# A change to a kernel

A Trainium2 kernel in raw Bass. Each change is traced through the code before it is run; then its result is given, and at the end why.

## The inputs

From the reference program:

~~~python
D_MODEL = 1024
BATCH = 1
SEQ = 512
DEPTH = 2
DEC_BATCH = 1
DEC_SEQ = 64
PAST_LEN = 512
CHUNK = 64
NORM_EPS = 1e-6
GLA_HEADS = 4
GLA_DV = D_MODEL // 2 // GLA_HEADS
GLA_DK = GLA_DV // 2
GLA_K = GLA_HEADS * GLA_DK
GLA_V = GLA_HEADS * GLA_DV
GLA_LR = 16
GLA_GATE_NORMALIZER = 16.0
RWKV_N = 64
RWKV_C = D_MODEL // 2
RWKV_HEADS = RWKV_C // RWKV_N
RWKV_W_LR = 64
RWKV_A_LR = 64
RWKV_G_LR = 128
RWKV_GN_EPS = 64e-5
GLA_COLS = 2 * GLA_K + 2 * GLA_V + GLA_LR
RWKV_COLS = 3 * RWKV_C + RWKV_W_LR + RWKV_A_LR + RWKV_G_LR
IN_COLS = GLA_COLS + RWKV_COLS
MIX_WIDTH = GLA_V + RWKV_C
D_FF = 2816
CONV_W = 3
kernel_name = 'hymba_gla_rwkv7_convffn_stream_step'
_drawn_inputs = setup_inputs
def setup_inputs(seed: int = 0) -> dict:
    key = jax.random.key(seed)
    ks = jax.random.split(key, 30)
    f32 = jnp.float32
    def nrm(k, shape, s):
        return jax.random.normal(k, shape, f32) * s
    return {
        'x_prompt': nrm(ks[0], (BATCH, SEQ, D_MODEL), 1.0),
        'x_sample': nrm(ks[1], (DEC_BATCH, DEC_SEQ, D_MODEL), 1.0),
        'state_gla': nrm(ks[2], (DEPTH, DEC_BATCH, GLA_HEADS, GLA_DK, GLA_DV), 0.1),
        'state_rwkv': nrm(ks[3], (DEPTH, DEC_BATCH, RWKV_HEADS, RWKV_N, RWKV_N), 0.1),
        'state_rwkv_shift': nrm(ks[4], (DEPTH, DEC_BATCH, RWKV_COLS), 1.0),
        'cache_ffn_conv': nrm(ks[5], (DEPTH, DEC_BATCH, CONV_W - 1, D_FF), 1.0),
        'norm_mix': 1.0 + nrm(ks[6], (DEPTH, D_MODEL), 0.02),
        'w_in': nrm(ks[7], (DEPTH, D_MODEL, IN_COLS), D_MODEL ** -0.5),
        'gla_gate_w2': nrm(ks[8], (DEPTH, GLA_LR, GLA_K), GLA_LR ** -0.5),
        'gla_gate_b': nrm(ks[9], (DEPTH, GLA_K), 0.1),
        'gla_norm_w': 1.0 + nrm(ks[10], (DEPTH, GLA_DV), 0.02),
        'rwkv_mu': jax.random.uniform(ks[11], (DEPTH, RWKV_COLS), f32),
        'rwkv_w0': nrm(ks[12], (DEPTH, RWKV_C), 0.5),
        'rwkv_w2': nrm(ks[13], (DEPTH, RWKV_W_LR, RWKV_C), 0.1),
        'rwkv_a0': nrm(ks[14], (DEPTH, RWKV_C), 0.1),
        'rwkv_a2': nrm(ks[15], (DEPTH, RWKV_A_LR, RWKV_C), 0.1),
        'rwkv_g2': nrm(ks[16], (DEPTH, RWKV_G_LR, RWKV_C), RWKV_G_LR ** -0.5),
        'rwkv_k_k': 0.85 + nrm(ks[17], (DEPTH, RWKV_C), 0.05),
        'rwkv_k_a': 1.0 + nrm(ks[18], (DEPTH, RWKV_C), 0.05),
        'rwkv_r_k': nrm(ks[19], (DEPTH, RWKV_HEADS, RWKV_N), 0.1),
        'rwkv_ln_w': 1.0 + nrm(ks[20], (DEPTH, RWKV_C), 0.02),
        'rwkv_ln_b': nrm(ks[21], (DEPTH, RWKV_C), 0.01),
        'w_out': nrm(ks[22], (DEPTH, MIX_WIDTH, D_MODEL), MIX_WIDTH ** -0.5),
        'norm_ffn': 1.0 + nrm(ks[23], (DEPTH, D_MODEL), 0.02),
        'ffn_w_up': nrm(ks[24], (DEPTH, D_MODEL, 2 * D_FF), D_MODEL ** -0.5),
        'ffn_conv_w': nrm(ks[25], (DEPTH, CONV_W, D_FF), CONV_W ** -0.5),
        'ffn_conv_b': nrm(ks[26], (DEPTH, D_FF), 0.01),
        'ffn_w_down': nrm(ks[27], (DEPTH, D_FF, D_MODEL), D_FF ** -0.5),
        'norm_final': 1.0 + nrm(ks[28], (D_MODEL,), 0.02),
    }
def setup_inputs(seed=0):
    import zlib
    import numpy as np
    out = dict(_drawn_inputs(seed))
    spreads = {}
    factors = {'gla_norm_w': 4.079,
     'rwkv_k_k': 14.052,
     'rwkv_ln_w': 5.299,
     'rwkv_ln_b': 21.455,
     'ffn_conv_b': 6.909,
     'norm_final': 7.498}
    for name, (base, spread) in spreads.items():
        noise = np.random.default_rng([zlib.crc32(name.encode()), seed]).standard_normal(out[name].shape)
        drawn = base * np.exp(spread * noise) if base else spread * noise
        out[name] = __import__('jax').numpy.asarray(drawn.astype(out[name].dtype))
    for name, factor in factors.items():
        out[name] = (out[name] * factor).astype(out[name].dtype)
    return out
~~~

## The kernel

This version passes the check below. Parts that the changes do not touch are left out, as marked.

~~~python
from contextlib import ExitStack
import concourse.bass as bass
from concourse import mybir
F32 = mybir.dt.float32
F32R = mybir.dt.float32r
BF16 = mybir.dt.bfloat16
ALU = mybir.AluOpType
ACT = mybir.ActivationFunctionType
P = 128
D = 1024
SEQ = 512
DEC = 64
DEPTH = 2
TOK = SEQ + DEC
C = 64
HT = TOK // 2
NCH = TOK // C
KT = D // P
# ... lines 19 to 21 left out
RC, RN = 512, 64
NP = RC // P
GLA_COLS = 2 * GK + 2 * GV + 16
RWKV_COLS = 3 * RC + 256
RT = RWKV_COLS // P
GT = (2 * GK + 2 * GV) // P
# ... lines 28 to 31 left out
FT = F // P // HALVES
# ... lines 33 to 50 left out
PAIRS = dict(rwkv=0, gla=RT // 2, out=RT // 2 + GT // 2, ffn=RT // 2 + GT // 2 + KT // 2)
# ... lines 52 to 56 left out
GROUPS = [(0, 1), (1, 2), (3, 2), (5, 2), (7, 2)]
# ... lines 58 to 69 left out
          "qe0", "ke0", "el0", "bv2", "qe1", "ke1", "el1", "bv3"]
F_DV = ["pad", "l0", "l1", "c1", "c2", "h0", "h1", "hl"]
def turn(s, l, pair):
    return l * PAIRS_OF_LAYER + pair
PE_F = ["gram", "tok", "L1A", "L1B", "L2A", "L2B", "L3A", "L3B", "L4A", "L4B", "L5A", "L5B"]
# ... lines 75 to 83 stand in the diff
PE_Y = ["ymean", "yvar"]
AC_Y = ["ysq", "yln", "yex"]
DV_C = ["yc"]
DV_Y = ["yn0", "yn1", "yn2", "yn3"]
PO_Y = ["yb", "y"]
AC_O = ["osq", "oln", "oex"]
O_AT = {0: 0, 2: 1, 4: 2, 6: 3, 7: 4}
Y_AT = {2: 0, 4: 1, 6: 2, 7: 3}
N_Y = len(Y_AT)
# ... lines 93 to 99 stand in the diff
            w_out, norm_ffn, ffn_w_up, ffn_conv_w, ffn_conv_b, ffn_w_down, norm_final,
            y_prompt, y_sample, gla_p, rwkv_p, shift_p, conv_p, gla_s, rwkv_s, shift_s, conv_s):
    with ExitStack() as ctx:
        def sb(name, shape, dt=F32, scope=ctx):
            return scope.enter_context(nc.sbuf_tensor(name, shape, dt))
        def sem(name):
            return ctx.enter_context(nc.semaphore(name))
# ... lines 107 to 137 left out
        whi = [sb(f"whi{s}", [P, FT * P], F32R) for s in range(2)]
        wlo = [sb(f"wlo{s}", [P, FT * P], F32R) for s in range(2)]
        Tall = sb("Tall", [P, NP, 580])
        T = [Tall[:, i, :] for i in range(4)]
        BV = Tall[:, :, 0:TOK]
# ... lines 143 to 161 left out
        EK = [cut([P, 2, 2, 2, P]) for _ in range(2)]
# ... lines 163 to 165 left out
        Z, Z1, W, U = (cut([P, NP, C]) for _ in range(4))
        Sraw = W
        Zc, Yc = (cut([P, NP, C]) for _ in range(2))
        St = cut([P, NP, C])
# ... lines 170 to 172 left out
        SQ = cut([P, 2, NP * 2 * C])
# ... lines 174 to 183 left out
        with ExitStack() as s2:
            sb("under_mh", [P, 4, TOK], scope=s2)
            mh = sb("mh", [P, KT, TOK], F32R, s2)
            sb("under_ml", [P, 2, TOK], scope=s2)
            ml = sb("ml", [P, KT, TOK], F32R, s2)
# ... lines 189 to 191 left out
        RW = sb("RW", [P, RT + 2 * NP, TOK])
        R, KK, KA = RW[:, 0:RT], RW[:, RT:RT + NP], RW[:, RT + NP:RT + 2 * NP]
        cum = sb("cum", [P, NP, NCH * CP])
        G = sb("G", [P, GT, TOK])
        cg = sb("cg", [P, 2, NCH * CP])
        gate = cum[:, :, 0:TOK]
        SgO = R[:, 12, 0:2 * GDV].rearrange("p (a b) -> p a b", b=GDV)
        StT = R[:, 12, 2 * GDV:2 * GDV + NP * C].rearrange("p (a b) -> p a b", b=C)
        PS = [ctx.enter_context(nc.psum_tensor(f"ps{i}", [P, 1024], F32)) for i in range(4)]
        def bank(b):
            return PS[b // 2][:, 512 * (b % 2):512 * (b % 2) + 512]
        gr = [bank(0), bank(1)]
        tk = [bank(2), bank(3)]
        zb, gb, pb = bank(4), bank(6), bank(7)
        out_banks = PS[2].rearrange("p (q n) -> p q n", q=2)
        nsum = PS[2]
        def acc(t):
            return t.rearrange("p (b t) -> p b t", t=512)[:, :, 0:HT]
        def by_half(ap):
            return ap.rearrange("p (b t) -> p b t", t=HT)
        def by_pair(t):
            return t.rearrange("p (x q) t -> p x q t", x=2)
        def from_rows(at):
            return out_banks[:, :, at:at + 2 * C].rearrange("p q (x t) -> p x q t", x=2)
        def pair3(ap, n=C):
            return ap.rearrange("p (a b) -> p a b", b=n)
# ... lines 218 to 231 left out
        w_lo = [sem(f"w_lo{s}") for s in range(2)]
# ... lines 233 to 247 left out
        r_scaled, r_own, r_pad, r_out = sem("r_scaled"), sem("r_own"), sem("r_pad"), sem("r_out")
        silu_done = sem("silu_done")
        pre_pe = sem("pre_pe")
        pre_act = sem("pre_act")
        pre_dve = sem("pre_dve")
# ... lines 253 to 259 stand in the diff
        pe_o, ac_o, dv_o, po_o = sem("pe_o"), sem("ac_o"), sem("dv_o"), sem("po_o")
        mo_hi, mo_lo, my_hi, my_lo = sem("mo_hi"), sem("mo_lo"), sem("my_hi"), sem("my_lo")
        up_pad = sem("up_pad")
        f_dve, f_cv, f_gelu, f_hi = sem("f_dve"), sem("f_cv"), sem("f_gelu"), sem("f_hi")
        kept = sem("kept")
# ... lines 265 to 272 left out
        def nth(order, n, name):
            return n * len(order) + order.index(name) + 1
# ... lines 275 to 282 left out
        def _(sp):
            def load(s, k, dst, src):
                sp.wait_ge(w_lo[s], k)
# ... lines 286 to 387 left out
        def _(po):
# ... lines 389 to 414 left out
            def masks(hp):
# ... lines 416 to 424 left out
                for m, step, sign in ((m_bd, -1, 1), (m_be, 1, -1)):
                    own = m[h, :]
# ... lines 427 to 440 left out
            for l in range(0, DEPTH):
# ... lines 442 to 455 left out
                def group(g):
                    c0, w = GROUPS[g][0] * C, GROUPS[g][1] * C
                    return l * len(GROUPS) + g, slice(c0, c0 + w)
# ... lines 459 to 487 left out
        def _(pe):
# ... lines 489 to 495 left out
            def passes(s, hi, lo, kt, kts):
                wh = whi[s][:, kt * P:(kt + 1) * P]
                wl = wlo[s][:, kt * P:(kt + 1) * P]
                for lhsT, rhs, a, z in ((wh, hi[:, kt], kt == 0, False), (wh, lo[:, kt], False, False),
                                        (wl, hi[:, kt], False, kt == kts - 1)):
                    mm = both(PS[s], lhsT, rhs, a, z)
                return mm
# ... lines 503 to 537 left out
            for l in range(0, DEPTH):
# ... lines 539 to 603 left out
                for t in range(0, GT):
                    dense(t % 2, turn(t % 2, l, PAIRS["gla"] + t // 2), xh, xl, KT)
                    if t in (2, 5, 8, 10):
# ... lines 607 to 609 left out
                        wide(PS[2], mean64[:, :], G[:, 8 + p]).then_inc(pre_pe, 1)
                    if t in (4, 6, 9, 11):
# ... lines 612 to 617 left out
                        wide(PS[3], g2[:, p * P:(p + 1) * P], R[:, 13]).then_inc(pre_pe, 1)
# ... lines 619 to 629 left out
                def front(sem_, order, j, name):
                    pe.wait_ge(sem_, nth(order, l * NCH + j, name))
                back = glas = front
# ... lines 633 to 686 left out
                def carried(i):
# ... lines 688 to 691 left out
                    else:
                        back(dv_b, DV_B, i - 1, "St")
                    for X in range(2):
                        for hp, q, p, own, tok_half in all_four(X):
                            mm = e.matmul(gr[hp][tok_half, X * C:(X + 1) * C], KK[own, p, cc], St[own, p, :],
                                          start=True, stop=True)
                    mm.then_inc(pe_b, 1)
                def carried_y(i):
# ... lines 700 to 706 stand in the diff
                    mm.then_inc(pe_b, 1)
                def solve_z(i):
                    front(ac_f, AC_F, i, "tok")
# ... lines 710 to 716 stand in the diff
                                          start=True, stop=True)
                    mm.then_inc(pe_b, 2 if i == 1 else 1)
                def solve_z1(i):
                    back(dv_b, DV_B, i, "Z")
                    front(dv_f, DV_F, i, "L5B")
                    for n, hp, X, o in solved(zb[:, 256:512]):
                        for h in HEADS:
                            mm = e.matmul(o[h], Tf[i % 2][h, n, :], Z[h, n, :], start=True, stop=True)
                    mm.then_inc(pe_b, 2 if i == 1 else 1)
                def solve_z2(i):
# ... lines 727 to 730 left out
                    mm.then_inc(pe_b, 1)
                def solve_u(i):
                    back(dv_b, DV_B, i, "W")
                    for n, hp, X, o in solved(zb[:, 256:512]):
                        for h in HEADS:
                            mm = e.matmul(o[h], Tf[i % 2][h, n, :], W[h, n, :], start=True, stop=True)
                    mm.then_inc(pe_b, 1)
                def outputs(i):
                    back(ac_b, AC_B, i, "U")
                    for X in range(2):
                        for hp, q, p, own, tok_half in all_four(X):
# ... lines 742 to 749 stand in the diff
                            e.matmul(out_banks[own, q, at:at + C], tok[i % 2][tok_half, X, 1, hp, :],
                                     tok[i % 2][tok_half, X, 2, hp, :], start=True, stop=False)
                        for hp, q, p, own, tok_half in all_four(X):
                            mm = e.matmul(out_banks[own, q, at:at + C], tok[i % 2][tok_half, X, 0, hp, :],
                                          U[tok_half, 2 * hp + X, :], start=False, stop=True)
                    mm.then_inc(pe_b, 1)
# ... lines 756 to 771 left out
                def gla_tokens(j):
                    cc = bass.ds(j * C, C)
                    glas(dv_g, DV_G, j, "scm")
                    for q, hp, h in gla_heads():
                        e.matmul(gb[h, q * GDV:(q + 1) * GDV], G[:, 4 + 2 * q + hp, cc], ident[:, :], start=True, stop=True)
                    for q, hp, h in gla_heads():
                        mm = e.matmul(gb[h, 256 + q * C:256 + (q + 1) * C], G[h, 2 + q, cc], ident2[h, :],
                                      start=True, stop=True)
                    mm.then_inc(pe_g, 1)
                def gla_out(j):
# ... lines 782 to 788 stand in the diff
                        pe.wait_ge(states_loaded, (l + 1) * 64)
                    for q in range(2):
                        for hp, h in enumerate(HEADS):
                            mm = e.matmul((zb, gb)[hp][:, q * C:(q + 1) * C], gtok[h, q * GDV:(q + 1) * GDV], scm[h, q, :],
                                          start=True, stop=j == 1)
                        if j != 1:
                            for hp, h in enumerate(HEADS):
                                mm = e.matmul((zb, gb)[hp][:, q * C:(q + 1) * C], Sg[h, q, :], G[h, q, cc],
                                              start=False, stop=True)
                    mm.then_inc(pe_g, 1)
                def gla_state(j):
                    glas(ac_g, AC_G, j, "oO")
                    for q in range(2):
                        o = gb[:, q * GDV:(q + 1) * GDV]
                        for h in HEADS:
                            mm = e.matmul(o[h], gtok[h, 256 + q * C:256 + (q + 1) * C], gtok[h, q * GDV:(q + 1) * GDV],
                                          start=True, stop=True)
                    mm.then_inc(pe_g, 1)
                def group_columns(g):
                    c0, w = GROUPS[g][0] * C, GROUPS[g][1] * C
                    return slice(c0, c0 + w), NP * w
# ... lines 810 to 816 stand in the diff
                        pe.wait_ge(ac_o, nth(AC_O, l * len(GROUPS), "oln"))
                    e.matmul(pb[:, 0:n], mean64[:, :], R[:, 0:4, cc], start=True, stop=True).then_inc(pe_y, 1)
                def post_squares_o(g):
                    m = l * len(GROUPS) + g
                    cc, n = group_columns(g)
                    pe.wait_ge(ac_o, nth(AC_O, m, "osq"))
                    if g == len(GROUPS) - 1:
                        pe.wait_ge(ac_y, nth(AC_Y, l * N_Y + g - 1, "yln"))
                    elif g > 0:
                        pe.wait_ge(dv_c, nth(DV_C, l * N_Y + g - 1, "yc"))
                    e.matmul(pb[:, 0:n], mean128[:, :], SQ[:, 1, 0:n], start=True, stop=True).then_inc(pe_o, 1)
                def post_squares_y(g):
                    m = l * N_Y + g
                    cc, n = group_columns(g)
                    pe.wait_ge(ac_y, nth(AC_Y, m, "ysq"))
                    if g + 1 < N_Y:
                        pe.wait_ge(ac_o, nth(AC_O, l * len(GROUPS) + g + 1, "oln"))
                    e.matmul(pb[:, 0:n], mean64[:, :], SQ[:, 0, 0:n], start=True, stop=True).then_inc(pe_y, 1)
                def chunk_mean(i, out, src):
                    return e.matmul(pair3(out), mean64[:, :], src, start=True, stop=True).then_inc(pe_e, 1)
                def ending(sem_, order, name):
                    pe.wait_ge(sem_, nth(order, l, name))
# ... lines 839 to 841 left out
                for i in range(-1, LAST):
                    j = i + 1
                    po_, py = O_AT.get(i), Y_AT.get(i)
# ... lines 845 to 884 left out
                    if py is not None and i < LAST - 1:
                        post_squares_y(py)
                    gla_out(j)
                    level(j, 0, 4)
                    level(j, 1, 4)
                    if i == LAST - 1:
                        post_squares_o(po_)
# ... lines 892 to 935 stand in the diff
                for h in range(HALVES):
                    for it in range(0, FT):
                        for s in range(2):
                            first = h == 0 and it == 0 and s == 0
                            dense(s, turn(s, l, PAIRS["ffn"] + h * FFN_PAIRS + it), xh, xl, KT,
# ... lines 941 to 975 left out
        def _(ac):
            e = nc.scalar
            def norm(c):
# ... lines 979 to 982 left out
                e.activation(nrs[:, :], nrs[:, :], ACT.Exp, scale=-0.5).then_inc(n_rs, 1)
            def split(s, k, width=KT * P):
                ac.wait_ge(w_loaded[s], 16 * k + 16)
                e.activation(whi[s][:, 0:width], raw[s][:, 0:width], ACT.Copy).then_inc(w_hi[s], 1)
# ... lines 987 to 990 left out
            def scaled_hi(c, k):
                e.activation(xh[:, k, :], x[:, k, :], ACT.Copy, scale=gain(c, k)).then_inc(n_hi, 1)
# ... lines 993 to 996 left out
            def added(l, pair, c, width, after, rows=False):
                for k in range(KT):
                    s, it = k % 2, k // 2
                    own = turn(s, l, pair + it)
                    ac.wait_ge(tile_done[s], own + 1)
# ... lines 1002 to 1004 left out
                    if c is not None:
                        ac.wait_ge(psum_free[s], own + 1)
                        if c < 2 * DEPTH:
                            scaled_hi(c, k)
                        else:
                            square(c, k)
                            e.activation(xg[:, k, :], x[:, k, :], ACT.Copy, scale=gain(c, k)).then_inc(n_t, 1)
# ... lines 1012 to 1045 left out
            for l in range(0, DEPTH):
# ... lines 1047 to 1050 left out
                def mine(name):
                    ac.wait_ge(pre_act, pre(PRE_AC, l, name))
# ... lines 1053 to 1145 left out
                def step(sem_, order, j, name):
                    ac.wait_ge(sem_, nth(order, l * NCH + j, name))
# ... lines 1148 to 1167 left out
                def copy_back(i, name, dst, src):
                    step(pe_b, PE_B, i, name)
                    e.activation(dst, pair3(src), ACT.Copy).then_inc(ac_b, 3 if i == 1 and name == "Z1" else 1)
                def group(g):
                    c0, w = GROUPS[g][0] * C, GROUPS[g][1] * C
                    return l * len(GROUPS) + g, slice(c0, c0 + w), w
# ... lines 1174 to 1184 left out
                def square_y(g):
                    m, cc, w = group_y(g)
                    ac.wait_ge(dv_c, nth(DV_C, m, "yc"))
                    if g > 0:
                        ac.wait_ge(dv_y, nth(DV_Y, m - 1, "yn3"))
                    e.activation(SQ[:, 0, 0:NP * w].rearrange("p (a t) -> p a t", t=w), R[:, 0:4, cc], ACT.Square)\
                     .then_inc(ac_y, 1)
                def log_o(g):
                    m, cc, w = group(g)
                    ac.wait_ge(pe_o, m + 1)
                    e.activation(SQ[:, 1, 0:NP * w], pb[:, 0:NP * w], ACT.Ln, bias=scal[:, 0:1]).then_inc(ac_o, 1)
                def log_y(g):
                    m, cc, w = group_y(g)
                    ac.wait_ge(pe_y, nth(PE_Y, m, "yvar"))
                    e.activation(SQ[:, 0, 0:NP * w], pb[:, 0:NP * w], ACT.Ln, bias=scal[:, 2:3]).then_inc(ac_y, 1)
                def rstd_o(g):
                    m, cc, w = group(g)
                    ac.wait_ge(ac_o, nth(AC_O, m, "oln"))
                    e.activation(SQ[:, 1, 0:NP * w], SQ[:, 1, 0:NP * w], ACT.Exp, scale=-0.5).then_inc(ac_o, 1)
                def rstd_y(g):
                    m, cc, w = group_y(g)
                    ac.wait_ge(ac_y, nth(AC_Y, m, "yln"))
                    e.activation(SQ[:, 0, 0:NP * w], SQ[:, 0, 0:NP * w], ACT.Exp, scale=-0.5).then_inc(ac_y, 1)
                def mixed_o(g):
# ... lines 1209 to 1211 left out
                    else:
                        ac.wait_ge(o_last, l + 1)
                    e.activation(mh[:, 0:4, cc], G[:, 4:8, cc], ACT.Copy).then_inc(mo_hi, 1)
                def mixed_y(g):
                    m, cc, w = group_y(g)
                    if g < N_Y - 1:
                        ac.wait_ge(po_y, nth(PO_Y, l * (N_Y - 1) + g, "y"))
                    else:
                        ac.wait_ge(dv_e, nth(DV_E, l, "y3" if g == N_Y - 1 else "y"))
                    e.activation(mh[:, 4:8, cc], R[:, 0:4, cc], ACT.Copy).then_inc(my_hi, 1)
                def square_chunk(name, src, dst):
                    ac.wait_ge(dv_e, nth(DV_E, l, "c" + name))
                    e.activation(dst, src, ACT.Square).then_inc(ac_e, 1)
                def log_chunk(name, src, dst):
                    ac.wait_ge(pe_e, nth(PE_E, l, "v" + name))
                    e.activation(dst, pair3(src), ACT.Ln, bias=scal[:, 2:3]).then_inc(ac_e, 1)
                for i in range(-1, LAST):
                    j = i + 1
                    po_, py = O_AT.get(i), Y_AT.get(i)
# ... lines 1231 to 1258 left out
                    e.activation(gtok[:, :], gb[:, 0:6 * C], ACT.Copy).then_inc(ac_g, 1)
# ... lines 1260 to 1266 left out
                    step(pe_g, PE_G, j, "out")
                    for hp in range(2):
                        e.activation(G[:, 4 + hp:7 + hp:2, bass.ds(j * C, C)], pair3((zb, gb)[hp][:, 0:2 * C]), ACT.Copy)\
                         .then_inc(ac_g, 1)
                    if j == LAST:
                        square_o(j // 2)
                    copy_powers(j, 0, 4)
# ... lines 1274 to 1296 stand in the diff
                split(0, turn(0, l, PAIRS["ffn"]) + 1)
                norm(l * NORMS + 1)
                def widen_tile(h, it, next_width):
                    t = (l * HALVES + h) * FT + it
                    f = h * FT + it
# ... lines 1302 to 1325 left out
            e.activation(trs[:, :], bank(3)[:, 0:5], ACT.Ln, scale=1.0 / KT, bias=scal[:, 0:1]).then_inc(y_rs, 1)
            ac.wait_ge(y_rs, 1)
            e.activation(trs[:, :], trs[:, :], ACT.Exp, scale=-0.5).then_inc(y_rs, 1)
            ac.wait_ge(y_rs, 2)
            for unit in Y_ACT:
                (b, half), (t0, w) = unit, BLOCKS[unit[0]]
                ac.wait_ge(y_turned, list(UNITS).index(unit) + 1)
                e.activation(yout[0:w, b, half * HALF:(half + 1) * HALF], bank(UNITS[unit])[0:w, :], ACT.Copy,
                             scale=trs[0:w, b:b + 1]).then_inc(y_act, 1)
        @block.vector
        def _(dv):
# ... lines 1337 to 1349 left out
            def add_square(c, k, s):
                dv.wait_ge(n_sq, (c - 1) * KT + k + 1)
                dv.wait_ge(n_acc, (c - 1) * (KT + 1) + k + 1)
                e.scalar_tensor_tensor(out=nacc, in0=nacc, scalar=1.0, in1=nsq[s], op0=ALU.mult, op1=ALU.add).then_inc(n_acc, 1)
# ... lines 1354 to 1360 left out
            for l in range(0, DEPTH):
# ... lines 1362 to 1364 left out
                e.tensor_scalar(one_ka[:, :], pcol("k_a", 0, NP), -1.0, 1.0, ALU.mult, ALU.add).then_inc(par_ready, 1)
                e.tensor_scalar(r_k64[:, :], pcol("r_k", 0, NP), 64.0, None, ALU.mult).then_inc(par_ready, 1)
                e.tensor_scalar(one_mu[:, :], pcol("mu", 0, RT), -1.0, 1.0, ALU.mult, ALU.add).then_inc(par_ready, 1)
# ... lines 1368 to 1372 left out
                def mine(name):
                    dv.wait_ge(pre_dve, pre(PRE_DV, l, name))
# ... lines 1375 to 1382 left out
                def low_rank():
                    pe_("lr")
                    e.tensor_tensor(by_half(G[:, 7, :]), acc(PS[2]), by_half(nrs[:, :]), ALU.mult).then_inc(pre_dve, 1)
# ... lines 1386 to 1564 left out
                def step(sem_, order, j, name):
                    dv.wait_ge(sem_, nth(order, l * NCH + j, name))
                def mask_inverse(j):
                    step(pe_f, PE_F, j, "gram")
                    det = DET[0].rearrange("p h x c t -> p (h x) c t")
                    e.tensor_tensor(det[:, :, 0, :], PS[0].rearrange("p (a b t) -> p a b t", a=4, b=2)[:, :, 0, C:2 * C],
                                    m_be[:, :].unsqueeze(1).broadcast_to([P, NP, C]), ALU.mult).then_inc(dv_f, 1)
                    e.tensor_tensor(DET[0][:, :, :, 2, :],
                                    PS[1].rearrange("p (h n) -> p h n", h=2)[:, :, 6 * C:8 * C]
                                    .rearrange("p h (x t) -> p h x t", x=2),
                                    m_bd[:, :].unsqueeze(1).unsqueeze(1).broadcast_to([P, 2, 2, C]), ALU.mult).then_inc(dv_f, 1)
                def mask_gram(j, hp):
                    e.tensor_tensor(EK[j % 2][:, hp].rearrange("p x b t -> p x (b t)"), gr[hp].rearrange("p (x n) -> p x n", x=2),
                                    m_gram[:, :, :].rearrange("p b t -> p (b t)").unsqueeze(1).broadcast_to([P, 2, 2 * P]),
                                    ALU.mult).then_inc(dv_f, 1)
                def add_power(j, X, k):
# ... lines 1581 to 1588 left out
                    e.tensor_tensor(dst, DET[(k + 1) % 2][:, X, :, 1, :], src, ALU.add).then_inc(dv_f, 1)
                def add_z(i):
                    step(pe_b, PE_B, i, "Z")
                    if i == 1:
                        e.tensor_copy(Z[:, :, :], pair3(zb[:, 0:256])).then_inc(dv_b, 1)
                    else:
                        step(ac_b, AC_B, i, "Zc")
# ... lines 1596 to 1607 stand in the diff
                    e.tensor_tensor(W[:, :, :], Z[:, :, :], pair3(zb[:, 0:256]), ALU.add).then_inc(dv_b, 1)
                def new_state(i):
                    decay = Plast[:, :, i:i + 1].broadcast_to([P, NP, C])
                    step(pe_b, PE_B, i, "S")
                    if i == 1:
                        e.tensor_tensor(by_pair(St), from_rows(2 * C), by_pair(decay), ALU.mult).then_inc(dv_b, 2)
                    else:
                        if i == 0:
                            dv.wait_ge(st_dve, l + 1)
                        else:
                            step(dv_b, DV_B, i - 1, "St")
                        e.tensor_tensor(by_pair(St), by_pair(St), from_rows(2 * C), ALU.add).then_inc(dv_b, 1)
                        step(dv_b, DV_B, i, "Sa")
                        e.tensor_tensor(St[:, :, :], St[:, :, :], decay, ALU.mult).then_inc(dv_b, 1)
# ... lines 1622 to 1625 left out
                def new_gla_state(j):
                    step(pe_g, PE_G, j, "state")
                    decay = EgL[:, :, j:j + 1].broadcast_to([P, 2, GDV])
                    if j == 1:
                        e.tensor_tensor(Sg[:, :, :], pair3(gb[:, 0:256], GDV), decay, ALU.mult).then_inc(dv_g, 2)
                    else:
                        if j > 0:
                            step(dv_g, DV_G, j - 1, "Sg")
                        e.tensor_tensor(Sg[:, :, :], Sg[:, :, :], pair3(gb[:, 0:256], GDV), ALU.add).then_inc(dv_g, 1)
                        step(dv_g, DV_G, j, "Sa")
                        e.tensor_tensor(Sg[:, :, :], Sg[:, :, :], decay, ALU.mult).then_inc(dv_g, 1)
                def group(g):
                    c0, w = GROUPS[g][0] * C, GROUPS[g][1] * C
                    return l * len(GROUPS) + g, slice(c0, c0 + w), w
# ... lines 1640 to 1642 left out
                def centre(g):
                    m, cc, w = group_y(g)
                    dv.wait_ge(pe_y, nth(PE_Y, m, "ymean"))
                    e.scalar_tensor_tensor(out=R[:, 0:4, cc], in0=pair3(pb[:, 0:NP * w], w), scalar=-1.0,
                                           in1=R[:, 0:4, cc], op0=ALU.mult, op1=ALU.add).then_inc(dv_c, 1)
                def scale_o(g):
                    m, cc, w = group(g)
                    dv.wait_ge(ac_o, nth(AC_O, m, "oex"))
                    e.scalar_tensor_tensor(out=G[:, 4:8, cc], in0=G[:, 4:8, cc], scalar=pcol("gla_w"),
                                           in1=pair3(SQ[:, 1, 0:NP * w], w), op0=ALU.mult, op1=ALU.mult).then_inc(dv_o, 1)
                def scale_y(g):
                    m, cc, w = group_y(g)
                    dv.wait_ge(ac_y, nth(AC_Y, m, "yex"))
                    for p in range(NP):
                        e.scalar_tensor_tensor(out=R[:, p, cc], in0=R[:, p, cc], scalar=pcol("ln_w", p),
                                               in1=SQ[:, 0, p * w:(p + 1) * w], op0=ALU.mult, op1=ALU.mult)\
                         .then_inc(dv_y, 1)
                def mixed_o(g):
                    m, cc, w = group(g)
                    dv.wait_ge(mo_hi, m + 1)
                    e.tensor_tensor(ml[:, 0:4, cc], G[:, 4:8, cc], mh[:, 0:4, cc].bitcast(F32), ALU.subtract).then_inc(mo_lo, 1)
                def mixed_y(g):
                    m, cc, w = group(g)
                    dv.wait_ge(my_hi, m + 1)
                    e.tensor_tensor(ml[:, 4:8, cc], R[:, 0:4, cc], mh[:, 4:8, cc].bitcast(F32), ALU.subtract).then_inc(my_lo, 1)
                def keep_states(c, src):
                    dv.wait_ge(st_pe, l * 3 + c)
                    e.tensor_copy(StT, pair3(src[:, 0:NP * C])).then_inc(kept, 1)
                def mine(name):
                    dv.wait_ge(dv_e, nth(DV_E, l, name))
                def chunk_centre(name, src, cc):
                    dv.wait_ge(pe_e, nth(PE_E, l, "m" + name))
                    e.scalar_tensor_tensor(out=R[:, 0:4, cc], in0=pair3(src), scalar=-1.0,
                                           in1=R[:, 0:4, cc], op0=ALU.mult, op1=ALU.add).then_inc(dv_e, 1)
                for i in range(-1, LAST):
                    j = i + 1
                    po_, py = O_AT.get(i), Y_AT.get(i)
                    if i == 0:
# ... lines 1681 to 1683 left out
                        e.tensor_copy(St[:, :, :], pair3(pb[:, 0:NP * C])).then_inc(st_dve, 1)
# ... lines 1685 to 1704 left out
                    for k in (2, 3, 4):
                        add_power(j, 0, k)
                        add_power(j, 1, k)
                        if k == 2 and i >= 0:
                            new_state(i)
                            add_y(i)
                    if i == LAST - 1:
                        mixed_o(i // 2)
                        mixed_y(i // 2 - 1)
# ... lines 1714 to 1752 stand in the diff
                e.tensor_copy(SgO, Sg[:, :, :]).then_inc(kept, 1)
                keep_states(3, zb)
                def add_tiles(pair, c=None):
                    if c is not None:
                        clear_squares()
                    for it in range(0, KT // 2):
                        for s in range(2):
                            xt = x[:, bass.ds(2 * it + s, 1), :].squeeze(1)
                            dv.wait_ge(tile_done[s], turn(s, l, pair + it) + 1)
                            e.tensor_tensor(by_half(xt), by_half(xt), acc(PS[s]), ALU.add).then_inc(psum_free[s], 1)
# ... lines 1763 to 1772 left out
                def widen(h):
                    for it in range(0, FT):
# ... lines 1775 to 1777 left out
                        def mine(name):
                            dv.wait_ge(f_dve, t * len(F_DV) + F_DV.index(name) + 1)
# ... lines 1780 to 1795 left out
                        e.scalar_tensor_tensor(out=cv[:, :], in0=up[:, 1:3 + TOK], scalar=par[:, cw + FF + f:cw + FF + f + 1],
                                               in1=cv[:, :], op0=ALU.mult, op1=ALU.add).then_inc(f_dve, 1)
                        mine("c1")
                        e.scalar_tensor_tensor(out=cv[:, :], in0=up[:, 2:4 + TOK],
                                               scalar=par[:, cw + 2 * FF + f:cw + 2 * FF + f + 1],
                                               in1=cv[:, :], op0=ALU.mult, op1=ALU.add).then_inc(f_dve, 1)
                        dv.wait_ge(tile_done[1], t1)
                        e.tensor_tensor(by_half(hf[:, :]), acc(PS[1]), by_half(nrs[:, :]), ALU.mult).then_inc(psum_free[1], 1)
# ... lines 1804 to 1842 left out
~~~

## The check

Each version is built for the chip and then run in the instruction-level simulator with its race detector on. The run must end, and the outputs must be finite and agree with the reference within bounds. A version can fail by a data race, a semaphore race, a deadlock, NaN or inf, wrong values, a read of memory that it has not written, or a refusal by the build. The simulator fills memory that was never written with NaN and refuses most reads of bytes that still belong to an earlier tile. The race detector takes semaphore waits and drains, with what follows from them, as order. Queue order serves between TensorE's matmuls and transposes, except in the row-tile case below; on another engine it does not order a compute instruction's write after an earlier compute instruction's read, whatever the distance. It also counts as data races, when nothing orders them, two engines on one PSUM bank and 32-partition quadrant, reads included; two matmuls from different row tiles of one tiling mode into one bank and quadrant; and two Pool instructions in which different Q7 cores both read or both write the same 16 partitions, the cores being counted from each operand's start partition. A wait on an engine's compute instruction covers its earlier compute instructions. Most reads of SBUF or PSUM bytes last written under another tensor's name are refused, padding included.

## Change 1, to the kernel above

~~~diff
--- before.py
+++ after.py
@@ -75,9 +75,10 @@
 AC_F = ["tok", "L1A", "L1B", "L2A", "L2B", "L3A", "L3B", "L4A", "L4B"]
 DV_F = ["E", "D", "MA", "MB", "L2A", "L2B", "L3A", "L3B", "L4A", "L4B", "L5A", "L5B"]
 PO_F = ["TA", "TB"]
-PE_B = ["Zc", "Z", "Yc", "Z1", "Z2", "U", "S"]
+PE_B = ["Zc", "Z", "Yc", "Z1", "Z2", "U", "Y", "S"]
 AC_B = ["Zc", "Yc", "Z1", "U"]
-DV_B = ["Z", "W", "Sa", "St", "Y"]
+DV_B = ["Z", "W", "Sa", "St"]
+DV_A = ["Y"]
 PE_G = ["scores", "tok", "out", "state"]
 AC_G = ["tok", "oE", "oO"]
 DV_G = ["scm", "Sa", "Sg"]
@@ -93,7 +94,7 @@
 LAST = NCH - 1
 PE_E = ["m7", "v7", "m8", "v8"]
 AC_E = ["s7", "l7", "s8", "l8", "rstd"]
-DV_E = ["c7", "y3b", "y3", "gb", "c8", "gy0", "gy1", "gy2", "gy3", "yr", "y"]
+DV_E = ["c7", "c8", "gy0", "gy1", "gy2", "gy3", "gb", "y3b", "y3", "yr", "y"]
 def program(nc, x_prompt, x_sample, state_gla, state_rwkv, state_rwkv_shift, cache_ffn_conv,
             norm_mix, w_in, gla_gate_w2, gla_gate_b, gla_norm_w, rwkv_mu, rwkv_w0, rwkv_w2,
             rwkv_a0, rwkv_a2, rwkv_g2, rwkv_k_k, rwkv_k_a, rwkv_r_k, rwkv_ln_w, rwkv_ln_b,
@@ -253,7 +254,7 @@
         st_pe = sem("st_pe")
         st_dve = sem("st_dve")
         pe_f, ac_f, dv_f, po_f = sem("pe_f"), sem("ac_f"), sem("dv_f"), sem("po_f")
-        pe_b, ac_b, dv_b = sem("pe_b"), sem("ac_b"), sem("dv_b")
+        pe_b, ac_b, dv_b, dv_a = sem("pe_b"), sem("ac_b"), sem("dv_b"), sem("dv_a")
         pe_g, ac_g, dv_g = sem("pe_g"), sem("ac_g"), sem("dv_g")
         pe_y, ac_y, dv_c, dv_y, po_y = sem("pe_y"), sem("ac_y"), sem("dv_c"), sem("dv_y"), sem("po_y")
         pe_e, ac_e, dv_e, o_last = sem("pe_e"), sem("ac_e"), sem("dv_e"), sem("o_last")
@@ -700,7 +701,7 @@
                     cc = bass.ds(i * C, C)
                     glas(dv_g, DV_G, i, "Sa")
                     if i > 0:
-                        back(dv_b, DV_B, i - 1, "Y")
+                        back(dv_a, DV_A, i - 1, "Y")
                     for p in range(NP):
                         for h in HEADS:
                             mm = e.matmul(gb[h, p * C:(p + 1) * C], St[h, p, :], R[h, p, cc], start=True, stop=True)
@@ -710,7 +711,7 @@
                     front(dv_f, DV_F, i, "MB")
                     glas(ac_g, AC_G, i, "oE")
                     if i > 0:
-                        back(dv_b, DV_B, i - 1, "Y")
+                        back(dv_a, DV_A, i - 1, "Y")
                     for n, hp, X, o in solved(zb):
                         for h in HEADS:
                             mm = e.matmul(o[h], EK[i % 2][h, hp, X, 1, C:2 * C], tok[i % 2][h, X, 2, hp, :],
@@ -742,8 +743,9 @@
                             e.matmul(out_banks[own, q, X * C:(X + 1) * C], tok[i % 2][tok_half, X, 2, hp, :],
                                      EK[i % 2][tok_half, hp, X, 1, 0:C], start=True, stop=False)
                         for hp, q, p, own, tok_half in all_four(X):
-                            e.matmul(out_banks[own, q, X * C:(X + 1) * C], U[tok_half, 2 * hp + X, :],
-                                     EK[i % 2][tok_half, hp, X, 0, 0:C], start=False, stop=True)
+                            mm = e.matmul(out_banks[own, q, X * C:(X + 1) * C], U[tok_half, 2 * hp + X, :],
+                                          EK[i % 2][tok_half, hp, X, 0, 0:C], start=False, stop=True)
+                    mm.then_inc(pe_b, 1)
                     for X in range(2):
                         at = (2 + X) * C
                         for hp, q, p, own, tok_half in all_four(X):
@@ -782,7 +784,7 @@
                     cc = bass.ds(j * C, C)
                     glas(ac_g, AC_G, j, "tok")
                     if j > 0:
-                        back(dv_b, DV_B, j - 1, "Y")
+                        back(dv_a, DV_A, j - 1, "Y")
                         glas(dv_g, DV_G, j - 1, "Sg")
                     else:
                         dve("bv3")
@@ -810,7 +812,7 @@
                 def post_means(g):
                     m = l * N_Y + g
                     cc, n = group_columns(g)
-                    back(dv_b, DV_B, sum(GROUPS[g]) - 1, "Y")
+                    back(dv_a, DV_A, sum(GROUPS[g]) - 1, "Y")
                     if g > 0:
                         pe.wait_ge(ac_y, nth(AC_Y, m - 1, "yln"))
                     else:
@@ -892,44 +894,55 @@
                     gla_state(j)
                     level(j, 0, 5)
                     level(j, 1, 5)
-                def out_part(s, kts):
+                def out_half(s, b, kts):
+                    groups = l * len(GROUPS) + (3 if b == 0 else len(GROUPS))
+                    if b == 0 and 0 in kts:
+                        pe.wait_ge(w_lo[s], turn(s, l, PAIRS["out"]) + 1)
                     if 0 in kts:
-                        pe.wait_ge(w_lo[s], turn(s, l, PAIRS["out"]) + 1)
-                        pe.wait_ge(mo_lo, (l + 1) * len(GROUPS))
+                        pe.wait_ge(mo_lo, groups)
                     if 4 in kts:
-                        pe.wait_ge(my_lo, (l + 1) * len(GROUPS))
+                        pe.wait_ge(my_lo, groups)
+                    own = slice(b * HT, (b + 1) * HT)
                     for kt in kts:
-                        mm = passes(s, mh, ml, kt, KT)
-                    if KT - 1 in kts:
+                        wh = whi[s][:, kt * P:(kt + 1) * P]
+                        wl = wlo[s][:, kt * P:(kt + 1) * P]
+                        e.matmul(acc(PS[s])[:, b], wh, mh[:, kt, own], start=kt == 0, stop=False)
+                        e.matmul(acc(PS[s])[:, b], wh, ml[:, kt, own], start=False, stop=False)
+                        mm = e.matmul(acc(PS[s])[:, b], wl, mh[:, kt, own], start=False, stop=kt == KT - 1)
+                    if b == 1 and KT - 1 in kts:
                         mm.then_inc(tile_done[s], 1)
                 seventh, eighth = slice((LAST - 1) * C, LAST * C), slice(LAST * C, TOK)
-                squares = SQ[:, 0, :].rearrange("p (a t) -> p a t", t=2 * C)
+                squares = SQ[:, 1, :].rearrange("p (a t) -> p a t", t=2 * C)
                 carried(LAST)
                 solve_z(LAST)
-                front(dv_f, DV_F, LAST, "L5A")
-                back(dv_b, DV_B, LAST - 1, "Y")
-                chunk_mean(7, bank(2)[:, 0:256], R[:, 0:4, seventh])
+                back(dv_a, DV_A, LAST - 1, "Y")
+                chunk_mean(7, bank(5)[:, 256:512], R[:, 0:4, seventh])
                 carried_y(LAST)
                 solve_z1(LAST)
+                front(dv_f, DV_F, LAST, "L5A")
+                out_half(1, 0, range(0, 2))
                 solve_z2(LAST)
+                out_half(1, 0, range(2, 4))
                 solve_u(LAST)
+                out_half(1, 0, range(4, 6))
+                outputs(LAST)
                 ending(ac_e, AC_E, "s7")
-                chunk_mean(7, bank(2)[:, 256:512], squares[:, :, 0:C])
-                outputs(LAST)
-                back(dv_b, DV_B, LAST, "Y")
+                chunk_mean(7, gb[:, 256:512], squares[:, :, 0:C])
+                out_half(1, 0, range(6, 7))
+                back(dv_a, DV_A, LAST, "Y")
                 pe.wait_ge(ac_o, nth(AC_O, (l + 1) * len(GROUPS) - 1, "oln"))
                 chunk_mean(8, pb[:, 0:256], R[:, 0:4, eighth])
+                out_half(1, 0, range(7, 8))
                 back(ac_b, AC_B, LAST, "Zc")
-                out_part(0, range(0, 1))
+                out_half(0, 0, range(0, 1))
                 ending(ac_e, AC_E, "s8")
                 chunk_mean(8, pb[:, 256:512], squares[:, :, C:2 * C])
+                out_half(0, 0, range(1, 8))
                 back(dv_b, DV_B, LAST, "St")
                 turn_state(St, zb)
-                out_part(0, range(1, 4))
-                ending(ac_e, AC_E, "l7")
-                out_part(1, range(0, 4))
-                out_part(0, range(4, 8))
-                out_part(1, range(4, 8))
+                for kts in (range(0, 4), range(4, 8)):
+                    for s in range(2):
+                        out_half(s, 1, kts)
                 for it in range(1, KT // 2):
                     for s in range(2):
                         dense(s, turn(s, l, PAIRS["out"] + it), mh, ml, KT)
@@ -1274,23 +1287,23 @@
                     copy_powers(j, 1, 4)
                     if i == LAST - 1:
                         log_o(po_)
-                        rstd_o(po_)
                 seventh, eighth = slice((LAST - 1) * C, LAST * C), slice(LAST * C, TOK)
-                squares = SQ[:, 0, :].rearrange("p (a t) -> p a t", t=2 * C)
+                squares = SQ[:, 1, :].rearrange("p (a t) -> p a t", t=2 * C)
                 copy_carried(LAST)
                 copy_carried_y(LAST)
+                copy_back(LAST, "Z1", Z1[:, :, :], zb[:, 256:512])
+                rstd_o(N_Y)
                 rstd_y(N_Y - 1)
-                copy_back(LAST, "Z1", Z1[:, :, :], zb[:, 256:512])
+                copy_back(LAST, "U", U[:, :, :], zb[:, 256:512])
+                ac.wait_ge(dv_o, (l + 1) * len(GROUPS))
+                square_chunk("7", R[:, 0:4, seventh], squares[:, :, 0:C])
                 mixed_o(N_Y)
-                ac.wait_ge(dv_y, nth(DV_Y, (l + 1) * N_Y - 1, "yn3"))
-                square_chunk("7", R[:, 0:4, seventh], squares[:, :, 0:C])
-                copy_back(LAST, "U", U[:, :, :], zb[:, 256:512])
-                log_chunk("7", bank(2)[:, 256:512], squares[:, :, 0:C])
+                log_chunk("7", gb[:, 256:512], squares[:, :, 0:C])
                 square_chunk("8", R[:, 0:4, eighth], squares[:, :, C:2 * C])
-                mixed_y(N_Y - 1)
                 log_chunk("8", pb[:, 256:512], squares[:, :, C:2 * C])
                 ac.wait_ge(ac_e, nth(AC_E, l, "l8"))
-                e.activation(SQ[:, 0, :], SQ[:, 0, :], ACT.Exp, scale=-0.5).then_inc(ac_e, 1)
+                e.activation(SQ[:, 1, :], SQ[:, 1, :], ACT.Exp, scale=-0.5).then_inc(ac_e, 1)
+                mixed_y(N_Y - 1)
                 mixed_y(N_Y)
                 added(l, PAIRS["out"], l * NORMS + 1, KT * P, KT * P)
                 ac.wait_ge(tile_done[0], turn(0, l, PAIRS["ffn"]) + 1)
@@ -1596,12 +1609,12 @@
                         e.tensor_tensor(Z[:, :, :], Zc[:, :, :], pair3(zb[:, 0:256]), ALU.add).then_inc(dv_b, 1)
                 def add_y(i):
                     y = by_pair(R[:, 0:4, bass.ds(i * C, C)])
-                    step(pe_b, PE_B, i, "S")
+                    step(pe_b, PE_B, i, "Y")
                     if i == 1:
-                        e.tensor_copy(y, from_rows(0)).then_inc(dv_b, 1)
+                        e.tensor_copy(y, from_rows(0)).then_inc(dv_a, 1)
                     else:
                         step(ac_b, AC_B, i, "Yc")
-                        e.tensor_tensor(y, by_pair(Yc), from_rows(0), ALU.add).then_inc(dv_b, 1)
+                        e.tensor_tensor(y, by_pair(Yc), from_rows(0), ALU.add).then_inc(dv_a, 1)
                 def add_rest(i):
                     step(pe_b, PE_B, i, "Z2")
                     step(dv_b, DV_B, i, "Z")
@@ -1714,39 +1727,37 @@
                     new_gla_state(j)
                     add_power(j, 0, 5)
                     add_power(j, 1, 5)
-                    if i == LAST - 1:
-                        scale_o(po_)
-                        dv.wait_ge(silu_done, (l + 1) * NP)
-                        dv.wait_ge(dv_o, (l + 1) * len(GROUPS))
-                        cc = group(po_)[1]
-                        e.tensor_tensor(G[:, 4:8, cc], G[:, 4:8, cc], G[:, 8:12, cc], ALU.mult).then_inc(o_last, 1)
                 seventh, eighth = slice((LAST - 1) * C, LAST * C), slice(LAST * C, TOK)
-                chunk_centre("7", bank(2)[:, 0:256], seventh)
+                add_z(LAST)
+                chunk_centre("7", bank(5)[:, 256:512], seventh)
+                add_rest(LAST)
+                scale_o(N_Y)
+                dv.wait_ge(silu_done, (l + 1) * NP)
+                dv.wait_ge(dv_o, (l + 1) * len(GROUPS))
+                cc = group(N_Y)[1]
+                e.tensor_tensor(G[:, 4:8, cc], G[:, 4:8, cc], G[:, 8:12, cc], ALU.mult).then_inc(o_last, 1)
+                add_y(LAST)
                 scale_y(N_Y - 1)
-                add_z(LAST)
-                add_rest(LAST)
+                chunk_centre("8", pb[:, 0:256], eighth)
                 mixed_o(N_Y)
                 act("g3")
-                cc = group(N_Y - 1)[1]
-                dv.wait_ge(dv_y, nth(DV_Y, (l + 1) * N_Y - 1, "yn3"))
-                e.tensor_tensor(R[:, 0:4, cc], R[:, 0:4, cc], BV[:, :, cc], ALU.add).then_inc(dv_e, 1)
-                mine("y3b")
-                e.tensor_tensor(R[:, 0:4, cc], R[:, 0:4, cc], gate[:, :, cc], ALU.mult).then_inc(dv_e, 1)
-                new_state(LAST)
-                add_y(LAST)
-                cc = group(N_Y)[1]
-                e.tensor_tensor(BV[:, :, cc], BV[:, :, cc], gate[:, :, cc], ALU.mult).then_inc(dv_e, 1)
-                chunk_centre("8", pb[:, 0:256], eighth)
                 dv.wait_ge(ac_e, nth(AC_E, l, "s8"))
                 for p in range(NP):
                     e.scalar_tensor_tensor(out=R[:, p, cc], in0=R[:, p, cc], scalar=pcol("ln_w", p),
                                            in1=gate[:, p, cc], op0=ALU.mult, op1=ALU.mult).then_inc(dv_e, 1)
-                mixed_y(N_Y - 1)
+                e.tensor_tensor(BV[:, :, cc], BV[:, :, cc], gate[:, :, cc], ALU.mult).then_inc(dv_e, 1)
+                new_state(LAST)
+                c3 = group(N_Y - 1)[1]
+                dv.wait_ge(dv_y, nth(DV_Y, (l + 1) * N_Y - 1, "yn3"))
+                e.tensor_tensor(R[:, 0:4, c3], R[:, 0:4, c3], BV[:, :, c3], ALU.add).then_inc(dv_e, 1)
+                mine("y3b")
+                e.tensor_tensor(R[:, 0:4, c3], R[:, 0:4, c3], gate[:, :, c3], ALU.mult).then_inc(dv_e, 1)
                 dv.wait_ge(ac_e, nth(AC_E, l, "rstd"))
                 mine("gy3")
-                e.tensor_tensor(R[:, 0:4, cc], R[:, 0:4, cc], pair3(SQ[:, 0, :], 2 * C), ALU.mult).then_inc(dv_e, 1)
+                e.tensor_tensor(R[:, 0:4, cc], R[:, 0:4, cc], pair3(SQ[:, 1, :], 2 * C), ALU.mult).then_inc(dv_e, 1)
                 mine("yr")
                 e.tensor_tensor(R[:, 0:4, cc], R[:, 0:4, cc], BV[:, :, cc], ALU.add).then_inc(dv_e, 1)
+                mixed_y(N_Y - 1)
                 mixed_y(N_Y)
                 dv.wait_ge(states_out, l * 128 + 64)
                 step(dv_g, DV_G, LAST, "Sg")
~~~

### Trace

Step 1, hunks in order.
- Tables: `PE_B` gains "Y" before "S" (8 names). "Y" leaves `DV_B` (4 names) for `DV_A`. `DV_E` is reordered.
- A new semaphore `dv_a`.
- `carried_y`, `solve_z`, `gla_out` and `post_means` wait on `dv_a` instead of `dv_b`.
- `outputs`: the last matmul of the y part now increments `pe_b`; the state part increments it again.
- PE tail: `out_part` becomes `out_half` (one 288-column half, one bank). Mean 7 goes to bank 5 and its variance to `gb`; squares are in `SQ[:, 1]`.
- ACT tail: `rstd_o` leaves the loop, squares move to `SQ[:, 1]`, copies are reordered.
- `add_y` waits for "Y" instead of "S" and increments `dv_a`.
- DV tail: `scale_o` and the `o_last` product move out of the loop; `add_y(LAST)` now precedes `new_state(LAST)`.

Step 2, counts. For i = 1, `solve_z` adds 2 (Zc, Z) and `solve_z1` adds 2 (Yc, Z1). Z2, U, Y and S add one each, so the total is 8 = `len(PE_B)`. At i = 8 the increments are Zc, Z, Yc, Z1, Z2, U, Y, S, matching the list. `dv_b` at i = 1 gets Z 1, W 1 and `new_state` 2, total 4. `dv_a` gets one per chunk. DV emits c7, c8, four gy, gb, y3b, y3, yr, y, which is the new `DV_E`. ACT emits s7, l7, s8, l8, rstd, which is `AC_E`. The counts agree.

Step 3, `out_half` thresholds. HT = 288 ends inside chunk 4, and groups 0 to 2 cover chunks 0 to 4. So `l * len(GROUPS) + 3` is enough for b = 0, and b = 1 asks for all five. At i = 7 DV runs `mixed_o(3)` and `mixed_y(2)`, so `my_lo` reaches l*5+3 before the tail. The producer of `w_lo[1]` is left out and cannot be checked.

Step 4, banks of the output product. `acc(PS[1])[:, 0]` is bank 2. DV's level-5 reads have ended by `front(dv_f, DV_F, LAST, "L5A")`, and `solve_z1` has already waited for "L5B". PS[0] starts after `back(ac_b, AC_B, LAST, "Zc")`. Each half opens with `start=kt == 0` in its own bank; means go to banks 5, 6 and 7, so no foreign start clears has_written bits of an open group.

Step 5, could mean 7 in bank 5 columns 256:512 meet another engine? Before its write, `back(dv_a, DV_A, LAST - 1, "Y")` covers `new_state(7)`, which the loop issues before `add_y(7)`. DV reads it in `chunk_centre("7", ...)`. The next PE write of bank 5 is `outputs(LAST)`, behind ACT's U, behind `solve_u`, behind DV's W, issued after `chunk_centre`. The chain closes it.

Step 6, variance 7 in `gb`. ACT's read of `gb` for Yc precedes its U copy, and `outputs(LAST)` waits for U. So the PE write is ordered behind that read. `log_chunk` waits for v7.

Step 7, `SQ[:, 1]`. `scale_o(4)` reads it; ACT waits `dv_o, (l + 1) * len(GROUPS)` before square 7 overwrites it. The logs wait for v7 and v8, the Exp waits for l8, and DV waits for rstd. Later, ACT's `mixed_y(N_Y)` waits for "y", which is behind DV's read for yr. This buffer is ordered.

Step 8, `add_y` inside the loop. It reads `from_rows(0)`, both `out_banks`, columns 0:128. PE writes columns 128:256 of the same banks after the "Y" increment. Can DV read then? At `k == 2` the code is `new_state(i)` followed by `add_y(i)`, and `new_state` waits `step(pe_b, PE_B, i, "S")`. DV has therefore passed S before the y read, for i = 0 to 7.

Step 9, the same question for i = 8. DV's tail runs `add_z(LAST)`, `chunk_centre("7", ...)`, `add_rest(LAST)`, `scale_o(N_Y)`, the `o_last` product, then `add_y(LAST)`. PE waits there are at most Z2 before `add_y`, which itself waits `step(pe_b, PE_B, i, "Y")`, value 8*8+7 = 71 for l = 0, and ACT's "Yc". S would be 72, and only `new_state(LAST)`, several instructions later, asks for it.
On PE the matmul carrying "Y" is followed without any wait by
`e.matmul(out_banks[own, q, at:at + C], ...)` with at = 128 and 192, for q = 0 and 1. These write banks 4 and 5. DV meanwhile executes `e.tensor_tensor(y, by_pair(Yc), from_rows(0), ALU.add)`, reading banks 4 and 5 on all 128 partitions.

Step 10, does anything else order the two? PE's state matmuls need only `tok` and U, long ready; none waits for `dv_a` of chunk 8. PE first waits for that Y after `out_half(1, 0, range(6, 7))`, past the state matmuls. DV's waits for `silu_done`, `dv_o` and oex come from work before S. No path leads from S to this read, nor from this read to the state writes. Disjoint columns give no shelter: the Trainium skill's PSUM page says two engines on the same bank and 32-partition quadrant collide whatever the address, with an error and mostly wrong reads. Both layers contain the pair.

Step 11, deadlock. PE's s7 wait needs ACT past `dv_o`, and DV's `scale_o` needs only oex, issued before the U copy. `mixed_o(N_Y)` on ACT needs `o_last`, which DV issues before `add_y(LAST)`. DV's `chunk_centre("8")` needs m8, which PE issues after Y. `mixed_y(3)` on ACT needs y3, emitted by DV before its rstd wait. The tail has no cycle.

Step 12, weighing. Counts, SQ reuse, relocated means and waits hold up on the printed lines. The fault is the early `add_y(LAST)`: released at "Y", it reads banks 4 and 5 while PE still owes them the state half. It is unordered on every schedule, so a race detector that counts bank and quadrant should report it. The forecast is a data race of the PSUM bank kind, first in layer 0's tail.

Verdict before the run: it fails with a data race (chance of passing: 4 in 100).

### Result

The version failed with a data race.

~~~text
PsumBankConflict: PSUM bank conflict (core 0): DVE READ(ps2) and the earlier PE WRITE(ps2) both use PSUM bank 4, partitions 0-31, and nothing orders them: the earlier instruction is PE instruction #3437 and engine DVE is only synchronized with PE instructions through #3424.
Prior Instruction I-5103 :  PE Matmult out=[dt.float32@ps2_set+192:[[1024, 64], [1, 64]]] in=[dt.float32@work_set+6464:[[9216, 64], [1, 64]], dt.float32@work_set+2432:[[9216, 64], [1, 64]]] start_tensor_calc=False stop_tensor_calc=True tile_size=(64, 64) tile_position=(0, 0) 
Current Instruction I-19544 : DVE TensorTensor wait:S[ac_b]>=34 out=[dt.float32@RW_set+512:[[12672, 128], [576, 4], [1, 64]]] in=[dt.float32@work_set+6912:[[9216, 128], [1, 256]], dt.float32@ps2_set:[[1024, 128], [64, 2], [512, 2], [1, 64]]] op=AluOpType.add  update:S[dv_a]++1
~~~

## Trying a fix

Steps 9 and 10 found this fault. The read waiting for `ac_b` >= 34 (4*8+2, "Yc") is `add_y(LAST)`; the write at `ps2_set+192` is a state matmul of `outputs(LAST)` in bank 4. Released at "Y", the read needs an order after "S".

~~~diff
--- before.py
+++ after.py
@@ -1610,5 +1610,5 @@
                 def add_y(i):
                     y = by_pair(R[:, 0:4, bass.ds(i * C, C)])
-                    step(pe_b, PE_B, i, "Y")
+                    step(pe_b, PE_B, i, "S")
                     if i == 1:
                         e.tensor_copy(y, from_rows(0)).then_inc(dv_a, 1)
~~~

"S" is on the last state matmul, so `add_y(LAST)` reads banks 4 and 5 after every write of `outputs(LAST)`. The next printed write there, `turn_state`, waits for "St", issued after `add_y(LAST)`. PE reaches "S" without needing this Y, so no cycle appears, and no count changes. The early `add_y`, `dv_a` and the interleaved tail stay. The remaining risk is a second fault in the tail's relocated buffers or in lines left out. Chance of passing: 85 in 100.

The patched version passed the check.

The run confirms that waiting for "S" clears the message and that no second fault shows in the simulator; the patched version was not run on a chip. The patch cures the fault. It gives up the overlap of `add_y(LAST)` with the state matmuls, which the split "Y" was for. The "Y" increment stays, with no printed waiter. So the try's "needs an order after "S"" is too narrow: making the state matmuls of `outputs(LAST)` wait for chunk 8's "Y" in `dv_a` would order the pair the other way, not run. That wait must be for the last chunk alone, because in the loop `new_state(i)` waits for "S" before `add_y(i)` and the two engines would deadlock.

## Why change 1 failed

The deciding rule is in the Trainium skill's PSUM page and in the stated check: two engines may not share a bank and 32-partition quadrant unordered, even at different columns. Before the change, `add_y` itself waited for "S", whose increment sits on the last state matmul, and matmuls complete in program order. The page reports an error and mostly wrong read data, so a chip would be harmed too where the accesses overlap; not run there.

The trace in hindsight. The forecast of the trace was right. Steps 9 and 10 decided it, and step 8 rightly cleared chunks 0 to 7 through `new_state(i)`. Step 3 left the producer of `w_lo[1]` open because its lines are left out, and step 10 took the producer of `silu_done` as work before "S", on unprinted lines. The patched version keeps the `out_half` order, the `SQ[:, 1]` reuse and the relocated means, so its pass settles for the simulator the doubts in steps 3 to 7 and 11. The collision in layer 1 is likely, but the message shows layer 0 only.

To carry over. When a semaphore point is split so that a consumer may start on part of a PSUM bank, check at every call site, the unrolled tail included, whether the producer still writes any column of that bank and quadrant. A wait in a neighbouring instruction protects only the sites where it comes first.
